# A change to a kernel

A Trainium2 kernel in raw Bass. Each change is traced through the code before it is run; then its result is given, and at the end why.

## The inputs

From the reference program:

~~~python
D_MODEL = 1024
BATCH = 1
SEQ = 512
DEPTH = 2
N_MEM = 256
HEAD_DIM = 64
ROPE_DIM = HEAD_DIM // 4
ROPE_THETA = 500000.0
RMS_EPS = 1e-6
N_TOK_HEADS = 12
N_MEM_HEADS = 4
MIX_WIDTH = (N_TOK_HEADS + N_MEM_HEADS) * HEAD_DIM
MEM_Q = N_MEM_HEADS * HEAD_DIM
D_FF = ((8 * D_MODEL // 3 + 255) // 256) * 256
Q_BLOCK = 128
DSA_KV_RANK = 128
DSA_NOPE = HEAD_DIM - ROPE_DIM
IDX_HEADS = 8
IDX_DIM = 64
DSA_TOPK_MAX = 256
DSA_COLS = [N_TOK_HEADS * HEAD_DIM, DSA_KV_RANK, ROPE_DIM,
            IDX_HEADS * IDX_DIM, IDX_DIM, IDX_HEADS, MEM_Q]
NSA_GROUPS = 2
NSA_HPG = N_TOK_HEADS // NSA_GROUPS
CMP_LEN = 32
CMP_STRIDE = 16
CMP_HIDDEN = 128
SLC_LEN = 64
SLC_TOP_MAX = 16
WIN = 512
NSA_Q_BLOCK = 64
FORCE_SCORE = 1e9
NSA_KV = NSA_GROUPS * HEAD_DIM
NSA_COLS = [N_TOK_HEADS * HEAD_DIM, NSA_KV, NSA_KV, NSA_KV, NSA_KV, NSA_KV, NSA_KV,
            N_TOK_HEADS * 3, MEM_Q]
N_A = (DEPTH + 1) // 2
N_B = DEPTH // 2
N_MIXERS = 2
N_GLA_LAYERS = (DEPTH + 1) // 2
def setup_inputs(seed=0):
    out = dict(first_inputs(seed))
    for name, value in second_inputs(seed + 1).items():
        if name != "x":
            out[name + "_2"] = value
    return out
def setup_inputs(seed=0):
    import zlib
    import numpy as np
    out = dict(_drawn_inputs(seed))
    spreads = {}
    factors = {'mem_norm': 8.0,
     'dsa_ckv_norm': 4.453,
     'nsa_cmp_pos_k': 64.0,
     'gla_b_gate_up_2': 8.0,
     'swa_sinks_2': 8.0,
     'ffn_norm': 3.913,
     'nsa_cmp_pos_v': 5.606,
     'nsa_cmp_k_w1': 4.038,
     'nsa_cmp_k_w2': 3.84}
    for name, (base, spread) in spreads.items():
        noise = np.random.default_rng([zlib.crc32(name.encode()), seed]).standard_normal(out[name].shape)
        drawn = base * np.exp(spread * noise) if base else spread * noise
        out[name] = __import__('jax').numpy.asarray(drawn.astype(out[name].dtype))
    for name, factor in factors.items():
        out[name] = (out[name] * factor).astype(out[name].dtype)
    return out
~~~

## The kernel

This version passes the check below. Parts that the changes do not touch are left out, as marked.

~~~python
from collections import namedtuple
from contextlib import ExitStack
import numpy as np
import concourse.bass as bass
from concourse import mybir
F32 = mybir.dt.float32
F32R = mybir.dt.float32r
BF16 = mybir.dt.bfloat16
I32 = mybir.dt.int32
ALU = mybir.AluOpType
ACT = mybir.ActivationFunctionType
AX = mybir.AxisListType
P = 128
SEQ, D, N_MEM, DEPTH = 512, 1024, 256, 2
KT = D // P
# ... lines 16 to 24 left out
GLA_HEADS, GLA_CHUNK = 4, 64
N_CHUNK = SEQ // GLA_CHUNK
GATE_NORM = 16.0
SWA_PAIRS = 8
# ... lines 29 to 31 left out
RING = 4
RAW = 2
AHEAD = RING - 1
# ... lines 35 to 71 left out
        for half in range(2):
# ... lines 73 to 79 left out
JOBS = plan()
# ... lines 81 to 86 left out
JOB, CHUNK, SMALL = {}, {}, {}
_chunks = _small = 0
for _name, _c in JOBS:
    CHUNK[_name], SMALL[_name] = _chunks, _small
# ... lines 91 to 102 left out
AFTER_ADD = ["mlppre0", "mixpre1", "mlppre1"]
# ... lines 104 to 114 left out
FIRST = {
# ... lines 116 to 121 left out
SWA_HEADS = 2 * SWA_PAIRS
# ... lines 123 to 129 left out
def numbered(kind):
    groups, n = [], UNIT0[kind]
    for places in groups_of(kind):
        units, start = [], 0
        for head, qt, branch in places:
            end = start + P * len(key_tiles(kind, qt))
# ... lines 136 to 139 left out
def key_tiles(kind, qt):
    if kind.startswith("mem"):
        return list(range(N_MEM // P))
    if kind == "swa":
        return [qt - 1, qt] if qt else [0]
    return list(range(qt + 1))
SWA_START = [sum(P * len(key_tiles("swa", before)) for before in range(qt)) for qt in range(TT + 1)]
# ... lines 147 to 150 left out
def program(nc, A):
    with ExitStack() as ctx:
# ... lines 153 to 156 left out
        with ExitStack() as s:
# ... lines 158 to 160 left out
            mem_hi = [sb("mem_hi0", [P, KT, N_MEM], F32R, s), mem_hi1]
            mem_lo = [sb("mem_lo0", [P, KT, N_MEM], F32R, s), mem_lo1]
# ... lines 163 to 246 left out
        with ExitStack() as s:
            sq_q = sb("sq_q", [P, KT, SEQ], where=s)
# ... lines 249 to 255 left out
            o_tok2 = sb("o_tok2", [P, TT, D], where=s)
# ... lines 257 to 264 left out
        with ExitStack() as s:
            h_hi = sb("h_hi", [P, KT, SEQ], F32R, s)
            h_lo = sb("h_lo", [P, KT, SEQ], F32R, s)
        with ExitStack() as s:
            prob_groups = sb("prob_groups", [P, 2 * 10 * P], where=s)
            probT_groups = sb("probT_groups", [P, 2 * 10 * P], where=s)
        h_room = sb("h_room", [P, 2 * KT, SEQ])
        tmp = sb("tmp", [P, 2, SEQ])
        sq = sb("sq", [P, 2, SEQ])
# ... lines 274 to 278 left out
        w_lo = sb("w_lo", [P, RING, KT * P], F32R)
# ... lines 280 to 302 left out
        def gains_at(name, k):
            return cols[:, bass.ds(GAINS.index(name) * KT + k, 1)]
        relu_l, weighed, rope_t0 = sq, [sqacc, spare], tmp
        prob, probT = tmp, sq
        bank = [ctx.enter_context(nc.psum_tensor(f"bank{b}", [P, SEQ], F32)) for b in range(8)]
        score_bank, probT_bank, o_bank = bank[2:4] + bank[0:2], bank[4:6], bank[6:8]
        def swa_part(t, head, first, end):
            start = 10 * P * (head % 2)
            return t[:, start + SWA_START[first]:start + SWA_START[end]]
        def swa_scores_bank(qt):
            return (score_bank[0], score_bank[1], of(f"sq{KT - 2}"), of(f"sq{KT - 1}"))[qt]
        def of_unit(t, head, qt):
            n = TT * (head % 2) + qt
            return t[:, n:n + 1]
        def of_head(t, head):
# ... lines 318 to 330 left out
        def concat_of(n):
            return (cat_hi, cat_lo) if n < 2 else (h_hi, h_lo)
# ... lines 333 to 354 left out
        hi_ready, lo_ready = sem("hi_ready"), sem("lo_ready")
# ... lines 356 to 383 left out
        q_rounded, q_split, k_rounded, k_split = sem("q_rounded"), sem("q_split"), sem("k_rounded"), sem("k_split")
        scores_ready, max_ready, probs_ready = sem("scores_ready"), sem("max_ready"), sem("probs_ready")
        masking = sem("masking")
        swa_turned, swa_moved, swa_valued, swa_out = sem("swa_turned"), [sem("swa_moved0"), sem("swa_moved1")], sem("swa_valued"), sem("swa_out")
# ... lines 388 to 392 left out
        cat_rounded, cat_split, first_query_moved = sem("cat_rounded"), sem("cat_split"), sem("first_query_moved")
# ... lines 394 to 412 left out
        def wait_product(eng, name, later=0):
            chunks = dict(JOBS)[name]
            if chunks:
                eng.wait_ge(chunks_used, CHUNK[name] + chunks + later)
            else:
                eng.wait_ge(small_done, SMALL[name] + 1)
# ... lines 419 to 489 left out
        def _(pool):
            def rest(t, per=0, i=0):
                pool.wait_ge(hi_ready, t + 1 + per * i)
                nc.gpsimd.tensor_tensor(w_lo[:, t % RING, :], w_raw[:, t % RAW, :],
                                        w_hi[:, t % RING, :].bitcast(F32), ALU.subtract).then_inc(lo_ready, 1)
            def rests(t, end):
                while t < end and t % RING:
                    rest(t)
                    t += 1
                loops = (end - t) // RING
                if loops:
                    with pool.Fori(0, loops) as i:
                        for u in range(RING):
                            rest(t + u, RING, i)
                for t in range(t + loops * RING, end):
                    rest(t)
# ... lines 506 to 512 left out
            def add_gated(k):
                units = group(1, k)
                head, first, second = units[0].head, units[0].qt, units[2].qt
# ... lines 516 to 528 left out
            def shift_sink(head):
                pool.wait_ge(max_ready, UNIT0["swa"] + TT * (head + 1))
# ... lines 531 to 534 left out
            def rests_behind(name):
                b = AFTER_ADD.index(name)
                def added(k):
                    pool.wait_ge(m_scaled, KT * b + k + 1)
                    nc.gpsimd.tensor_tensor(x[:, k, :], x[:, k, :], tmp[:, ADDED_BY_POOL.index(k), :], ALU.add).then_inc(x_added_by_pool, 1)
                def rest_of(k):
                    pool.wait_ge(gain_made, RESTS_BY_POOL * b + k + 1)
                    nc.gpsimd.tensor_tensor(h_lo[:, k, :], gained[:, k, :], h_hi[:, k, :].bitcast(F32), ALU.subtract).then_inc(post_split[1], 1)
# ... lines 543 to 547 left out
            def norms(start, names):
                for name in names:
                    end = CHUNK[FIRST[name]] + AHEAD
# ... lines 551 to 570 left out
            rests(7, 8)
            for k in range(KT):
                pool.wait_ge(mem_gained, k + 1)
                nc.gpsimd.tensor_tensor(mem_lo[1][:, k, :], memx[:, k, :], mem_hi[1][:, k, :].bitcast(F32), ALU.subtract).then_inc(mem_rest, 1)
            rests(8, 9)
# ... lines 576 to 579 left out
            end = CHUNK["wo0.0"] + AHEAD
            rests(start, end - 1)
            pool.wait_ge(q_split, 2)
# ... lines 583 to 585 left out
            rests(end - 1, end)
            start = end
            end = CHUNK["wo1.0"] + AHEAD
            for pairs, chunk in (((0, 1, 2), "gates"), ((3,), "qmem1.0"), ((4,), "wo1.0"), ((5,), "wo1.1")):
                rests(start, CHUNK[chunk] + 1)
# ... lines 591 to 593 left out
            rests(start, end - 1)
            memory_queries_scaled(1, qmem1, rstd_nsa)
            rests(end - 1, end)
            for k in range(len(groups_of("nsa"))):
# ... lines 598 to 606 stand in the diff
            rests(start, N_CHUNKS)
            for n, k in enumerate(range(BY_PE, KT - 1)):
                pool.wait_ge(m_scaled, KT * len(FOLLOWED) + LAST_ORDER.index(k) + 1)
# ... lines 610 to 613 left out
        def _(pe):
# ... lines 615 to 617 left out
            def chunk_ready(t, per=0, i=0):
                pe.wait_ge(lo_ready, t + 1 + per * i)
            def three(out, w, xs, first, last, swap=False):
                (wh, wl), (xh, xl) = w, xs
                for n, (a, b) in enumerate(((wh, xh), (wh, xl), (wl, xh))):
                    if swap:
                        a, b = b, a
                    r = nc.tensor.matmul(out, a, b, start=first and n == 0, stop=last and n == 2)
                return r
# ... lines 627 to 629 left out
            def two_after_post(names, norm):
                b, tiles = AFTER_ADD.index(norm), [(CHUNK[name], of(name)[:, :]) for name in names]
# ... lines 632 to 662 left out
            def add_scaled(post, k):
                pe.wait_ge(m_scaled, KT * SUMMED.index(post) + LAST_ORDER.index(k) + 1)
                nc.tensor.matmul(x_bank(k), ident[:, :], tmp[:, k % 2, :], start=False, stop=True).then_inc(x_summed, 1)
# ... lines 666 to 677 left out
            def column_tile(name, hs=(h_hi, h_lo), n=SEQ, last=True, norm=None, gla=False):
# ... lines 679 to 681 left out
                for k in range(0 if norm else KT):
                    if gla:
                        pe.wait_ge(go_split, k + 1)
                    r = three(of(name)[:, 0:n], slot(t, k), (hs[0][:, k, :], hs[1][:, k, :]), k == 0, last and k == KT - 1)
                if norm:
                    r = after_norm(of(name)[:, 0:n], t, hs, norm)
                if last:
                    r.then_inc(chunks_used, 1)
            def first_column_tiles():
                t = CHUNK["kx"]
                pe.wait_ge(hi_ready, t + 1)
                for k in range(KT):
                    wh, wl = slot(t, k)
                    rounded("attn0", k)
                    nc.tensor.matmul(of("kx")[:, :], wh, h_hi[:, k, :], start=k == 0, stop=False)
                    if k:
                        normed("attn0", k - 1)
                        nc.tensor.matmul(of("kx")[:, :], slot(t, k - 1)[0], h_lo[:, k - 1, :], start=False, stop=False)
                    if k == 0:
                        chunk_ready(t)
                    nc.tensor.matmul(of("kx")[:, :], wl, h_hi[:, k, :], start=False, stop=False)
                normed("attn0", KT - 1)
                nc.tensor.matmul(of("kx")[:, :], slot(t, KT - 1)[0], h_lo[:, KT - 1, :], start=False, stop=True).then_inc(chunks_used, 1)
                t = CHUNK["qidx0"]
                pe.wait_ge(hi_ready, t + 1)
                for k in range(KT):
                    nc.tensor.matmul(of("qidx0")[:, :], slot(t, k)[0], h_hi[:, k, :], start=k == 0, stop=False)
                    nc.tensor.matmul(of("qidx0")[:, :], slot(t, k)[0], h_lo[:, k, :], start=False, stop=False)
                chunk_ready(t)
# ... lines 711 to 727 stand in the diff
                bank_free(JOB[job])
                if name != "widx":
                    wait_evacuated(pe, name)
# ... lines 731 to 748 left out
            def spread(out, by_token, tiles=TT):
                for a in range(tiles):
# ... lines 751 to 760 left out
            def sum_post(name):
                job, follow, s = f"sum.{name}", name in FOLLOWED, SUMS.index(name)
                bank_free(JOB[job])
                first = name.startswith("mlppost")
# ... lines 765 to 825 left out
            def group_transposes(unit):
                pe.wait_ge(probs_ready, unit.n + 3)
                pe.wait_ge(probT_ready[unit.n % 2], unit.n // 2 + 1)
                weights = in_group(prob_groups, unit)
# ... lines 830 to 833 left out
            def group_values(units):
                if units[0].n >= 8:
                    pe.wait_ge(o_done, units[0].n - 2)
                for place, unit in enumerate(units):
                    pe.wait_ge(probT_ready[unit.n % 2], unit.n // 2 + 2)
                    weights, kts = in_group(probT_groups, unit), key_tiles(unit.kind, unit.qt)
# ... lines 840 to 912 left out
            def swa_scores(head, qt):
                if head:
                    pe.wait_ge(probs_ready, UNIT0["swa"] + TT * (head - 1) + qt + 3)
                if qt == 0:
                    pe.wait_ge(q_split, 2 * 12 + head + 1)
                kts = key_tiles("swa", qt)
                out = swa_scores_bank(qt)[:, 0:P * len(kts)]
                for part, k in enumerate(k_swa):
                    r = nc.tensor.matmul(out, q_swa[:, head, qt * P:(qt + 1) * P], k[:, head // 8, kts[0] * P:(qt + 1) * P],
                                         start=part == 0, stop=part == 1)
                r.then_inc(scores_ready, 1)
            def swa_transposes(head, half):
                pe.wait_ge(probs_ready, UNIT0["swa"] + TT * head + 2 * half + 4)
                if head:
                    pe.wait_ge(swa_moved[half], head)
                for c in range(SWA_START[2 * half], SWA_START[2 * half + 2], P):
                    to = c - SWA_START[2 * half]
                    r = nc.tensor.transpose(probT_bank[half][:, to:to + P], prob_swa[:, head % 2, c:c + P], ident[:, :])
                r.then_inc(swa_turned, 1)
            def swa_values(head):
                if head >= 2:
                    pe.wait_ge(swa_out, head - 1)
                sums = o_bank[head % 2][:, 0:TT * (HD + 1)].rearrange("p (a n) -> p a n", a=TT)
                for qt in range(TT):
                    if qt % 2 == 0:
                        pe.wait_ge(swa_moved[qt // 2], head + 1)
                    weights, kts = swa_part(probT_groups, head, qt, qt + 1), key_tiles("swa", qt)
                    for n, kt in enumerate(kts):
                        for rows in (slice(0, HD), slice(HD, P)):
# ... lines 942 to 974 stand in the diff
                for j in range(2, 4):
                    turn_output(n, prefix, o_tok, j)
                bank_free(JOB[follow])
                chunk_ready(t)
                for k in range(KT):
                    pe.wait_ge(cat_split, KT * n + k + 1)
                    r = three(of(follow)[:, :], slot(t, k), (hs[0][:, k, :], hs[1][:, k, :]), k == 0, k == KT - 1)
                    if k + 4 < KT:
                        turn_output(n, prefix, o_tok, k + 4)
                r.then_inc(chunks_used, 1)
            def turn_output(n, prefix, o_tok, j):
                out = of(f"{prefix}.{j}")
                if n < 2:
                    outputs_there(n, j)
                if j >= 4:
                    pe.wait_ge(cat_split, KT * n + j - 3)
                for a in range(TT):
                    r = nc.tensor.transpose(out[:, a * P:(a + 1) * P], o_tok[:, a, j * P:(j + 1) * P], ident[:, :])
                r.then_inc(small_done, 1)
            def up(prefix, tiles, norm):
                n0, t0 = JOB[f"{prefix}.0"], CHUNK[f"{prefix}.0"]
                def products(u, i=0):
                    bank_free(n0 + u, 4, i)
                    chunk_ready(t0 + u, 4, i)
                    out = bank[(n0 + u) % 2][:, :]
                    for k in range(KT):
                        r = three(out, slot(t0 + u, k), (h_hi[:, k, :], h_lo[:, k, :]), k == 0, k == KT - 1)
# ... lines 1002 to 1009 left out
            def up_late(prefix, tiles, norm):
# ... lines 1011 to 1019 left out
                after_norm(tile(0), t0, (h_hi, h_lo), norm).then_inc(chunks_used, 1)
# ... lines 1021 to 1060 left out
            def turn(name):
                wait_evacuated(pe, name)
                nc.tensor.matmul(turned_bank(name)[:, :], perm[:, :], rope_tile(name)[0], start=True, stop=True).then_inc(turned, 1)
# ... lines 1064 to 1078 left out
            turn("qidx3")
# ... lines 1080 to 1095 left out
            token_tiles("mv0", 2, range(2), (mem_hi[0], mem_lo[0]))
# ... lines 1097 to 1101 left out
            nc.tensor.matmul(of("dsa_k")[:, :], w_uk[:, :], ckv_n[:, :], start=True, stop=True).then_inc(small_done, 1)
            for a in range(TT):
                r = nc.tensor.matmul(of("dsa_v")[:, a * HD:(a + 1) * HD], ckv_n[:, a * P:(a + 1) * P], w_uv[:, :], start=True, stop=True)
# ... lines 1105 to 1111 stand in the diff
                chunk_ready(t)
                for k in range(KT):
                    if k in middle:
                        query_turn(middle[k])
                    r = three(of(name)[:, :], slot(t, k), (h_hi[:, k, :], h_lo[:, k, :]), k == 0, k == KT - 1)
                r.then_inc(chunks_used, 1)
            def query_turn(j):
                pe.wait_ge(q_crossed, j + 1)
                nc.tensor.matmul(of(f"q0.{j}")[:, :], perm[:, :], tmp[:, j % 2, :], start=False, stop=True, skip_group_check=True).then_inc(q_turned, 1)
# ... lines 1121 to 1127 left out
            pe.wait_ge(q_split, 2)
            filler(6, bank[2])
            wait_evacuated(pe, "mv1")
            pe.wait_ge(k_split, 1)
            pe.wait_ge(q_split, 12)
# ... lines 1133 to 1137 left out
            for l in range(DEPTH):
                if l == 1:
# ... lines 1140 to 1198 left out
                    def first_group_scores(half):
                        if half == 0:
                            pe.wait_ge(cmp_shifted, TOK_HEADS // 2)
                            pe.wait_ge(q_split, 24)
# ... lines 1203 to 1258 left out
            def gla_states(h):
# ... lines 1260 to 1262 left out
                last = N_CHUNK - 1
                if h:
                    pe.wait_ge(state_made, last * h)
                for n in range(last):
                    o = GLA_CHUNK * (n % 2)
                    if n >= 4:
                        pe.wait_ge(state_made, last * h + n - 3)
# ... lines 1270 to 1310 left out
            for l in range(DEPTH):
                if l == 1:
# ... lines 1313 to 1335 left out
                    def third_scores():
                        wait_evacuated(pe, f"sq{KT - 2}")
# ... lines 1338 to 1341 left out
                    wait_evacuated(pe, f"sq{KT - 1}")
# ... lines 1343 to 1366 left out
        def _(act):
            following = [0]
            def split(t, per=0, i=0):
                act.wait_ge(raw_loaded[t % RAW], 16 * (t // RAW + 1) + 16 * per // RAW * i)
                if per or t >= RING:
                    act.wait_ge(chunks_used, t - RING + 1 + per * i)
                nc.scalar.activation(w_hi[:, t % RING, :], w_raw[:, t % RAW, :], ACT.Copy).then_inc(hi_ready, 1)
            def split_ahead(t):
                while following[0] <= min(t + AHEAD, N_CHUNKS - 1):
                    split(following[0])
                    following[0] += 1
            def product(name, c=None):
                n = dict(JOBS)[name]
                if n:
                    split_ahead(CHUNK[name] + n - 1)
                wait_product(act, name)
            def move(name, out, src=None, func=ACT.Copy, **how):
                product(name)
                nc.scalar.activation(out, of(name)[:, 0:SEQ] if src is None else src, func, **how).then_inc(evacuated[JOB[name] % 2], 1)
# ... lines 1386 to 1393 left out
            def round_gained(name):
                b = AFTER_ADD.index(name)
                def rounded(k):
                    wait_added(act, b, k)
                    nc.scalar.activation(h_hi[:, k, :], added_tile(k), ACT.Identity, scale=col(name, k)).then_inc(gain_rounded, 1)
# ... lines 1399 to 1420 left out
            def move_now(name, out, src=None, **how):
                wait_product(act, name)
                nc.scalar.activation(out, of(name)[:, 0:SEQ] if src is None else src, ACT.Copy, **how).then_inc(evacuated[JOB[name] % 2], 1)
# ... lines 1424 to 1451 left out
            def round_queries(kind, j, tile, heads=(0, 1), **how):
                for hh, (part, hi, _) in enumerate(both_heads(kind, j, tile)):
                    if hh not in heads:
                        continue
                    nc.scalar.activation(hi, part, ACT.Copy, **how).then_inc(q_rounded, 1)
# ... lines 1457 to 1459 left out
            def group_exponentials(unit):
# ... lines 1461 to 1463 left out
                weights = in_group(prob_groups, unit)
# ... lines 1465 to 1467 left out
            def group_move(unit):
# ... lines 1469 to 1471 left out
                weights = in_group(probT_groups, unit)
                nc.scalar.activation(weights, probT_bank[unit.n % 2][:, 0:weights.shape[1]], ACT.Copy).then_inc(probT_ready[unit.n % 2], 1)
# ... lines 1474 to 1510 left out
            def swa_exponentials(head, qts):
                for qt in qts:
                    act.wait_ge(max_ready, UNIT0["swa"] + TT * head + qt + 1)
                    if head >= 2:
                        act.wait_ge(swa_turned, 2 * (head - 2) + qt // 2 + 1)
                    weights = prob_swa[:, head % 2, SWA_START[qt]:SWA_START[qt + 1]]
                    nc.scalar.activation(weights, swa_scores_bank(qt)[:, 0:P * len(key_tiles("swa", qt))], ACT.Exp, bias=of_unit(nmax, head, qt),
                                         scale=-1.0).then_inc(probs_ready, 1)
            def swa_move(head, half):
                act.wait_ge(swa_turned, 2 * head + half + 1)
                if head >= 2:
                    act.wait_ge(swa_valued, head - 1)
                weights = swa_part(probT_groups, head, 2 * half, 2 * half + 2)
                columns = SWA_START[2 * half + 2] - SWA_START[2 * half]
                nc.scalar.activation(weights, probT_bank[half][:, 0:columns], ACT.Copy).then_inc(swa_moved[half], 1)
            def sink_exponential(head):
                act.wait_ge(sink_shifted, head + 1)
                if head >= 2:
                    act.wait_ge(swa_out, head - 1)
                nc.scalar.activation(of_head(sinkexp, head), of_head(sink_shift, head), ACT.Exp).then_inc(sink_ready, 1)
            def concat(prefix, n):
                hi, _ = concat_of(n)
                for j in range(KT):
                    name = f"{prefix}.{j}"
                    product(name)
                    nc.scalar.activation(hi[:, j, :], of(name)[:, :], ACT.Copy).then_inc(cat_rounded, 1)
            def loop(t0, steps, per, body):
                split_ahead(t0 - 1)
# ... lines 1539 to 1542 left out
                if over:
                    last = steps - 1
                    body(last, lambda u: split_ahead(t0 + per * last + u))
            def up_gated(l):
                t0 = CHUNK[f"up{l}.0"]
                def body(i, ahead):
                    for f in range(2):
# ... lines 1550 to 1552 left out
                        nc.scalar.activation(sq[:, f, :], sq[:, f, :], ACT.Silu).then_inc(silu_done, 1)
                        ahead(2 * f + 1)
                        act.wait_ge(act_made, c + 1 + 2 * i)
                        nc.scalar.activation(act_hi[:, bass.ds(2 * i + f, 1), :].rearrange("p a n -> p (a n)"), tmp[:, f, :], ACT.Copy).then_inc(act_rounded, 1)
                loop(t0, FT // 2, 4, body)
            def up_relu(l, half):
                t0, n0 = CHUNK[f"mup{l}{half}.0"], JOB[f"mup{l}{half}.0"]
                c0 = 2 * FT + HALF_FT * (2 * l + half)
                def body(i, ahead):
                    for f in range(4):
# ... lines 1563 to 1565 left out
                        nc.scalar.activation(sq[:, f % 2, :], bank[(n0 + f) % 2][:, :], ACT.Relu).then_inc(relu_done, 1)
                        act.wait_ge(act_made, c0 + f + 1 + 4 * i)
                        nc.scalar.activation(mact_hi[:, bass.ds(4 * i + f, 1), :].rearrange("p a n -> p (a n)"), tmp[:, f % 2, :], ACT.Copy).then_inc(act_rounded, 1)
                loop(t0, HALF_FT // 4, 4, body)
            def down(prefix, per_tile, step, name, src):
                t0, n0 = CHUNK[f"{prefix}.0"], JOB[f"{prefix}.0"]
                def body(i, ahead):
                    for j in range(step):
# ... lines 1574 to 1582 left out
                        nc.scalar.activation(sq[:, j % 2, :], tile, ACT.Square).then_inc(sq_done, 1)
# ... lines 1584 to 1597 left out
            def memory_hi(l):
                for k in range(KT):
                    nc.scalar.activation(mem_hi[l][:, k, :], memx[:, k, :], ACT.Identity, scale=col(f"mem{l}", k)).then_inc(mem_rounded, 1)
# ... lines 1601 to 1617 left out
            for k in range(KT):
                act.wait_ge(x_in[k], 16)
                nc.scalar.activation(h_hi[:, k, :], x[:, k, :], ACT.Identity, scale=col("attn0", k)).then_inc(gain_rounded, 1)
# ... lines 1621 to 1704 left out
            for l in range(DEPTH):
                if l == 1:
# ... lines 1707 to 1716 left out
                    def round_rotated(j):
                        act.wait_ge(roped, 8 + j)
                        round_queries("nsa", j, q1r[:, j % 2, :])
# ... lines 1720 to 1731 left out
                    product("cmp_k")
# ... lines 1733 to 1737 left out
                    product("cmp_v")
# ... lines 1739 to 1742 left out
                    r.then_inc(evacuated[JOB["cmp_v"] % 2], 1)
                    for j in range(4, 6):
                        move(f"q1.{j}", q1[:, j, :], scale=SCALE)
# ... lines 1746 to 1752 stand in the diff
                        r.then_inc(evacuated[JOB[name] % 2], 1)
# ... lines 1754 to 1759 stand in the diff
                    round_rotated(5)
                    move("qmem1.0", qmem1[:, 0, :], scale=SCALE)
                    product("gatesT")
# ... lines 1763 to 1767 left out
                concat(f"cat{l}", l)
                for j in range(KT):
                    split_ahead(CHUNK[f"wo{l}.{j}"])
                    wait_evacuated(act, f"wo{l}.{j}")
                    nc.scalar.activation(h_hi[:, j, :], x[:, j, :], ACT.Identity, scale=col(f"ffn{l}", j)).then_inc(gain_rounded, 1)
# ... lines 1773 to 1779 left out
            split_ahead(CHUNK["gk0"])
# ... lines 1781 to 1797 left out
            def gla_values(h, part):
                name, first = f"gv{h}.{part}", 2 * (part == "b")
# ... lines 1800 to 1819 left out
            for stage, h in GLA_STAGES:
# ... lines 1821 to 1824 left out
                elif stage == "keys":
                    name = f"gket{h}"
                    move(name, k_endT[:, h % 2, :, :], of(name)[:, :].rearrange("p (a n) -> p a n", a=TT))
                elif stage == "outputs":
                    if h:
                        act.wait_ge(go_rooted, h)
                    for a in range(TT):
                        act.wait_ge(go_ready, 2 * h + a // 2 + 1)
                        of_tokens = slice(a % 2 * 2 * P, (a % 2 + 1) * 2 * P)
                        nc.scalar.activation(sq[:, a // 2, of_tokens], go_bank[a // 2][:, of_tokens], ACT.Square,
# ... lines 1835 to 1839 left out
                elif stage == "split":
# ... lines 1841 to 1844 left out
            for l in range(DEPTH):
                if l == 1:
                    split_ahead(CHUNK["sk"])
                    root_late("mixpre1")
                    split_ahead(CHUNK["sv"])
                    act.wait_ge(swa_biased, 1)
                    round_keys(sk[:, :], k_swa[0])
# ... lines 1852 to 1861 stand in the diff
                        if head + 2 < SWA_HEADS:
                            swa_exponentials(head + 2, (0, 1))
                        swa_move(head + 1, 1)
# ... lines 1865 to 1874 stand in the diff
                    split_ahead(CHUNK[f"mix{l}.{j}"])
                    wait_evacuated(act, f"mix{l}.{j}")
                    square(j, f"mixpost{l}", m[:, j, :])
                name = f"mix{l}.{KT - 1}"
                product(name)
# ... lines 1880 to 1899 left out
        def _(dve):
# ... lines 1901 to 1974 left out
            def rest_of_queries(kind, j, tile, heads=(0, 1)):
                dve.wait_ge(q_rounded, 2 * (split_queries(kind)[2] + j) + 2)
                for hh, (part, hi, lo) in enumerate(both_heads(kind, j, tile)):
                    if hh not in heads:
                        continue
                    nc.vector.tensor_tensor(lo, part, hi.bitcast(F32), ALU.subtract).then_inc(q_split, 1)
# ... lines 1981 to 1998 left out
            def group_move(unit):
# ... lines 2000 to 2002 left out
                weights = in_group(probT_groups, unit)
                nc.vector.tensor_copy(weights, probT_bank[unit.n % 2][:, 0:weights.shape[1]]).then_inc(probT_ready[unit.n % 2], 1)
# ... lines 2005 to 2082 left out
            def swa_maximum(head, qt):
                dve.wait_ge(scores_ready, UNIT0["swa"] + TT * head + qt + 1)
                if head >= 2 and qt == 0:
                    dve.wait_ge(sink_shifted, head - 1)
                n = P * len(key_tiles("swa", qt))
                masked_minimum(swa_scores_bank(qt)[:, 0:n], masks_b[:, 2 * P - n:2 * P], nsinks[:, head:head + 1], TT * (head % 2) + qt)
            def swa_output(head):
                sums = o_bank[head % 2][:, 0:TT * (HD + 1)].rearrange("p (a n) -> p a n", a=TT)
                dve.wait_ge(swa_valued, head + 1)
                dve.wait_ge(sink_ready, head + 1)
                nc.vector.tensor_tensor(of_head(oscale, head), sums[:, :, HD], of_head(sinkexp, head), ALU.add).then_inc(sum_ready, 1)
                dve.wait_ge(sum_ready, head + 1)
                nc.vector.reciprocal(of_head(rinv, head), of_head(oscale, head)).then_inc(rinv_ready, 1)
# ... lines 2096 to 2104 stand in the diff
            def rest_late(name, k):
                dve.wait_ge(gain_rounded, KT * GAINED.index(name) + k + 1)
                nc.vector.scalar_tensor_tensor(h_lo[:, k, :], x[:, k, :], col(name, k), h_hi[:, k, :].bitcast(F32),
# ... lines 2108 to 2113 left out
            def up_gated(l):
                n0, t0 = JOB[f"up{l}.0"], CHUNK[f"up{l}.0"]
                with dve.Fori(0, FT // 2) as i:
                    for f in range(2):
# ... lines 2118 to 2120 left out
                        nc.vector.tensor_tensor(sq[:, f, :], bank[b % 2][:, :], rstd_late[:, :], ALU.mult).then_inc(gate_normed, 1)
# ... lines 2122 to 2124 left out
                        nc.vector.tensor_tensor(tmp[:, f, :], bank[(b + 1) % 2][:, :], rstd_late[:, :], ALU.mult).then_inc(up_normed, 1)
# ... lines 2126 to 2128 left out
                        nc.vector.tensor_tensor(tmp[:, f, :], sq[:, f, :], tmp[:, f, :], ALU.mult).then_inc(act_made, 1)
# ... lines 2130 to 2133 left out
            def up_relu(l, half):
                n0, t0 = JOB[f"mup{l}{half}.0"], CHUNK[f"mup{l}{half}.0"]
                c0, r0 = 2 * FT + HALF_FT * (2 * l + half), HALF_FT * (2 * l + half)
                with dve.Fori(0, HALF_FT // 4) as i:
                    for f in range(4):
                        b = n0 + f
                        dve.wait_ge(relu_done, r0 + f + 1 + 4 * i)
                        nc.vector.tensor_tensor(tmp[:, f % 2, :], sq[:, f % 2, :], bank[b % 2][:, :], ALU.mult).then_inc(act_made, 1)
# ... lines 2142 to 2147 left out
            def down(prefix, per_tile, step_, name, dst, add):
# ... lines 2149 to 2152 left out
                def tiles(i, last=False):
                    for j in range(step_):
# ... lines 2155 to 2170 left out
                        if name == "final":
                            dve.wait_ge(gained_sq_done, j + 1 + step_ * i)
                            dve.wait_ge(gained_sq_added, j + 2 + step_ * i)
                            nc.vector.tensor_tensor(spare[:, :], spare[:, :], tmp[:, j % 2, :], ALU.add).then_inc(gained_sq_added, 1)
# ... lines 2175 to 2247 left out
            def rest_of_rotated(j):
                dve.wait_ge(q_rounded, 2 * j + 2)
                for part, hi, lo in both_heads("dsa", j, of(f"q0.{j}")):
                    nc.vector.scalar_tensor_tensor(lo, part, SCALE, hi.bitcast(F32), ALU.mult, ALU.subtract).then_inc(q_split, 1)
# ... lines 2252 to 2265 left out
            for l in range(DEPTH):
                if l == 1:
                    inverse_late("attn1", rstd_nsa)
                    def compressed_input(name, c):
                        wait_product(dve, name)
                        nc.vector.tensor_tensor(tmp[:, c, :], of(name)[:, :], rstd_nsa[:, :], ALU.mult).then_inc(evacuated[JOB[name] % 2], 1)
# ... lines 2272 to 2336 left out
            def gla_gate(h):
# ... lines 2338 to 2351 left out
                last = cum[:, :, GLA_CHUNK - 1:GLA_CHUNK].to_broadcast([P, N_CHUNK, GLA_CHUNK])
                nc.vector.tensor_tensor(g_end[:, :].rearrange("p (n c) -> p n c", c=GLA_CHUNK), last, cum, ALU.subtract).then_inc(g_diffed, 1)
# ... lines 2354 to 2420 left out
            for l in range(DEPTH):
                if l == 1:
# ... lines 2423 to 2445 left out
                    last = KT - 1
                    for j in range(last):
                        projected(f"sq{j}", j + 2, sq_q[:, j, :], col("swa_b_q", j), SCALE)
                        if 0 < j < last - 1:
# ... lines 2450 to 2458 stand in the diff
                        if head + 2 < SWA_HEADS:
                            for qt in (0, 1):
                                swa_maximum(head + 2, qt)
                        if head >= 0:
                            swa_output(head)
                        if head + 2 < SWA_HEADS:
                            for qt in (2, 3):
# ... lines 2466 to 2476 stand in the diff
                    wait_product(dve, name)
                    if j == KT - 1:
                        dve.wait_ge(sq_done, KT * SUMS.index(f"mixpost{l}") + KT)
# ... lines 2480 to 2487 left out
                def add_normed_before(name):
# ... lines 2489 to 2492 left out
                    def scaled(k):
                        if k in ADDED_BY_POOL:
                            to = tmp[:, ADDED_BY_POOL.index(k), :]
# ... lines 2496 to 2587 left out
        for half in range(2):
# ... lines 2589 to 2596 left out
    half = ROPE // 2
# ... lines 2598 to 2651 left out
~~~

## The check

Each version is built for the chip and then run in the instruction-level simulator with its race detector on. The run must end, and the outputs must be finite and agree with the reference within bounds. A version can fail by a data race, a semaphore race, a deadlock, NaN or inf, wrong values, a read of memory that it has not written, or a refusal by the build. The simulator fills memory that was never written with NaN and refuses most reads of bytes that still belong to an earlier tile.

## Change 1, to the kernel above

~~~diff
--- before.py
+++ after.py
@@ -598,9 +598,7 @@
                 add_gated(k)
             start = norms(end, ["mlppre0", "mixpre1"])
             end = CHUNK["mix1.0"] + AHEAD
-            rests(start, end - 1)
-            pool.wait_ge(q_split, 36)
-            rests(end - 1, end)
+            rests(start, end)
             for head in range(SWA_HEADS):
                 shift_sink(head)
             start = norms(end, ["mlppre1"])
@@ -711,17 +709,29 @@
                 for k in range(KT):
                     r = nc.tensor.matmul(of("qidx0")[:, :], slot(t, k)[1], h_hi[:, k, :], start=False, stop=k == KT - 1)
                 r.then_inc(chunks_used, 1)
-            def token_tiles(name, chunks, tiles, hs=(h_hi, h_lo)):
+            def token_tiles(name, chunks, tiles, hs=(h_hi, h_lo), rests_last=False):
                 t = CHUNK[name]
                 assert t % RING < RING - 1
                 bank_free(JOB[name])
-                chunk_ready(t + 1)
+                if rests_last:
+                    pe.wait_ge(hi_ready, t + 2)
+                else:
+                    chunk_ready(t + 1)
                 for n, a in enumerate(tiles):
                     for k in range(KT):
                         w = [part[:, t % RING:t % RING + 2, k * P:(k + 1) * P] for part in (w_hi, w_lo)]
                         xs = (hs[0][:, k, a * P:(a + 1) * P], hs[1][:, k, a * P:(a + 1) * P])
                         out = of(name)[:, n * 2 * P:(n + 1) * 2 * P].rearrange("p (c n) -> p c n", c=2)
-                        r = three(out, w, xs, k == 0, k == KT - 1, swap=True)
+                        if rests_last:
+                            for x_part in xs:
+                                nc.tensor.matmul(out, x_part, w[0], start=k == 0 and x_part is xs[0], stop=False)
+                        else:
+                            r = three(out, w, xs, k == 0, k == KT - 1, swap=True)
+                    if rests_last:
+                        chunk_ready(t + 1)
+                        for k in range(KT):
+                            r = nc.tensor.matmul(out, hs[0][:, k, a * P:(a + 1) * P], w_lo[:, t % RING:t % RING + 2, k * P:(k + 1) * P],
+                                                 start=False, stop=k == KT - 1)
                 r.then_inc(*((chunks_used, 2) if chunks else (small_done, 1)))
             def to_tokens(name, tile):
                 job = f"{name}T"
@@ -942,33 +952,35 @@
                             r = nc.tensor.matmul(sums[rows, qt, :], weights[:, n * P + rows.start:n * P + rows.stop], sv[:, kt, head // 8, :],
                                                  start=n == 0, stop=n == len(kts) - 1)
                 r.then_inc(swa_valued, 1)
+            def swa_turn(j):
+                pe.wait_ge(swa_out, 2 * j + 2)
+                turn_output(2, "scat", o_tok2, j)
             def swa_round(head):
                 swa_transposes(head + 1, 0)
                 if head + 2 < SWA_HEADS:
                     for qt in (0, 1):
                         swa_scores(head + 2, qt)
                 swa_values(head)
+                if head + 2 == SWA_HEADS:
+                    swa_turn(0)
                 swa_transposes(head + 1, 1)
                 if head + 2 < SWA_HEADS:
                     for qt in (2, 3):
                         swa_scores(head + 2, qt)
             def swa_concat():
                 t = CHUNK["mix1.0"]
-                def turn(j):
-                    pe.wait_ge(swa_out, 2 * j + 2)
-                    turn_output(2, "scat", o_tok2, j)
-                turn(0)
-                turn(1)
+                swa_turn(1)
+                pe.wait_ge(swa_moved[0], SWA_HEADS)
+                swa_turn(2)
                 swa_values(SWA_HEADS - 1)
-                turn(2)
-                turn(3)
+                swa_turn(3)
                 bank_free(JOB["mix1.0"])
                 chunk_ready(t)
                 for k in range(KT):
                     pe.wait_ge(cat_split, KT * 2 + k + 1)
                     r = three(of("mix1.0")[:, :], slot(t, k), (h_hi[:, k, :], h_lo[:, k, :]), k == 0, k == KT - 1)
                     if k + 4 < KT:
-                        turn(k + 4)
+                        swa_turn(k + 4)
                 r.then_inc(chunks_used, 1)
             def concat(n, prefix, kind, units, follow, hs):
                 o_tok, t = output_of(kind), CHUNK[follow]
@@ -1105,7 +1117,7 @@
             r.then_inc(small_done, 1)
             for j in range(2):
                 memory_keys(1, j)
-            token_tiles("mv1", 2, range(2), (mem_hi[1], mem_lo[1]))
+            token_tiles("mv1", 2, range(2), (mem_hi[1], mem_lo[1]), rests_last=True)
             def query_tile(j, middle={}):
                 name = f"q0.{j}"
                 t = CHUNK[name]
@@ -1746,7 +1758,7 @@
                         round_rotated(j - 4)
                     act.wait_ge(inverse_ready, INVERSES.index("inv.attn1") + 1)
                     def values(name, first):
-                        product(name)
+                        wait_product(act, name)
                         for n in range(2):
                             src = of(name)[:, n * 2 * P:(n + 1) * 2 * P].rearrange("p (b n) -> p b n", b=4)
                             r = nc.scalar.activation(v_nsa[:, first + n, :, 0:HD], src, ACT.Identity, scale=inv_root[:, first + n:first + n + 1])
@@ -1754,6 +1766,7 @@
                     values("vsw.a", 0)
                     round_rotated(2)
                     values("vsw.b", 2)
+                    split_ahead(CHUNK["vsw.b"] + 1)
                     round_rotated(3)
                     move("gates", diag[:, :], scale=-1.0)
                     round_rotated(4)
@@ -1852,10 +1865,9 @@
                     split_ahead(CHUNK["sq0"])
                     move("svT", sv[:, :, :, 0:HD], of("svT")[:, :].rearrange("p (a l n) -> p a l n", a=TT, l=2))
                     for j in range(KT - 1):
-                        split_ahead(CHUNK[f"sq{j}"])
+                        split_ahead(CHUNK[f"sq{j + 1}"])
                         act.wait_ge(swa_biased, j + 3)
                         round_queries("swa", j, sq_q[:, j, :])
-                    split_ahead(CHUNK[f"sq{KT - 1}"])
                     swa_exponentials(0, range(TT))
                     for head in range(-1, SWA_HEADS - 1):
                         swa_move(head + 1, 0)
@@ -1865,10 +1877,9 @@
                         if head + 2 < SWA_HEADS:
                             swa_exponentials(head + 2, (2, 3))
                         sink_exponential(head + 1)
-                        if head == 0:
+                        if head in (1, 3):
                             act.wait_ge(swa_biased, KT + 2)
-                            round_queries("swa", KT - 1, sq_q[:, KT - 1, :])
-                    act.wait_ge(swa_valued, SWA_HEADS)
+                            round_queries("swa", KT - 1, sq_q[:, KT - 1, :], [head // 2])
                     concat("scat", 2)
                 call(ACT.Sqrt)
                 for j in range(KT - 1):
@@ -2096,9 +2107,9 @@
                 dve.wait_ge(rinv_ready, INVERTED + head + 1)
                 inverse = of_head(rinv, head).unsqueeze(2).to_broadcast([P, TT, HD])
                 nc.vector.tensor_tensor(o_tok2[:, :, head * HD:head * HD + HD], sums[:, :, 0:HD], inverse, ALU.mult).then_inc(swa_out, 1)
-            def concat(prefix, n):
+            def concat(prefix, n, js=range(KT)):
                 hi, lo = concat_of(n)
-                for j in range(KT):
+                for j in js:
                     name = f"{prefix}.{j}"
                     dve.wait_ge(cat_rounded, KT * n + j + 1)
                     nc.vector.tensor_tensor(lo[:, j, :], of(name)[:, :], hi[:, j, :].bitcast(F32), ALU.subtract).then_inc(cat_split, 1)
@@ -2450,9 +2461,7 @@
                             rest_of_queries("swa", j - 1, sq_q[:, j - 1, :])
                     swa_maximum(0, 0)
                     swa_maximum(0, 1)
-                    rest_of_queries("swa", last - 2, sq_q[:, last - 2, :], [0])
                     swa_maximum(0, 2)
-                    rest_of_queries("swa", last - 2, sq_q[:, last - 2, :], [1])
                     scaled_by_root(f"sq{last}", sq_q[:, last, :])
                     swa_maximum(0, 3)
                     for head in range(-1, SWA_HEADS):
@@ -2466,11 +2475,12 @@
                                 swa_maximum(head + 2, qt)
                         if head == -1:
                             biased(last + 2, sq_q[:, last, :], col("swa_b_q", last), SCALE)
-                        elif head in (0, 1):
-                            rest_of_queries("swa", last - 1, sq_q[:, last - 1, :], [head])
-                        elif head in (2, 3):
-                            rest_of_queries("swa", last, sq_q[:, last, :], [head - 2])
-                    concat("scat", 2)
+                        elif head < 6:
+                            j = last - 2 + head // 2
+                            rest_of_queries("swa", j, sq_q[:, j, :], [head % 2])
+                        elif head == SWA_HEADS - 2:
+                            concat("scat", 2, range(2))
+                    concat("scat", 2, range(2, KT))
                 zero_sum(f"mixpost{l}")
                 for j in range(KT):
                     name = f"mix{l}.{j}"
~~~

### Trace

1. Hunks in order:
- Pool: `pool.wait_ge(q_split, 36)` goes; `rests(start, end)` runs whole (w_lo, lo_ready).
- PE `token_tiles`: a `rests_last` mode, w_hi products first (hi_ready, lo_ready, one PSUM bank).
- PE sliding-window part: `swa_turn(0)` moves into `swa_round(14)`, `swa_turn(2)` ahead of `swa_values(15)` (o_tok2, scat banks, small_done, swa_moved).
- PE: `mv1` uses `rests_last`.
- ACT `values`: `product` becomes `wait_product`; `split_ahead(CHUNK["vsw.b"] + 1)` comes later.
- ACT queries: splits one tile earlier, tile 7 rounded at heads 1 and 3; `act.wait_ge(swa_valued, SWA_HEADS)` removed before `concat("scat", 2)`.
- DVE `concat` takes `js`; query rests for tiles 5 to 7 move to heads 0 to 5; `concat("scat", 2, range(2))` runs at head 14.

2. Pool. Does the removed wait protect w_lo? `rest(t)` waits `hi_ready >= t + 1`, and ACT's `split(t)` waits `chunks_used >= t - RING + 1` before that increment. The slot's last reader is therefore done before `rest` writes it. The wait is not needed for this memory.

3. `rests_last`. With `swap`, the old products are (xh, wh), (xl, wh), (xh, wl). The new ones are the same, with wl last. Start holds only for k = 0 and `x_part is xs[0]`; stop holds for k = 7 of the last pass. Tile n = 1 starts after tile n = 0 has finished its sum, so clearing the bank's bits harms nothing. w_hi of chunks t and t+1 is there at `hi_ready >= t + 2`; w_lo is there after `chunk_ready(t + 1)`. mem_hi[1] and mem_lo[1] are already operands of `memory_keys(1, j)` ahead on PE, whose own waits are left out. Nothing printed fails here.

4. `values`. Can ACT wait for chunks it never split? `move("q1.5", ...)` splits through CHUNK["q1.5"] + 3. The plan lines are left out, so the place of vsw in it is not printed. For vsw.b, the old call's furthest split is chunk t + 4, which waits `chunks_used >= t + 1`, reached only by earlier chunks plus one of vsw.b's own two. If vsw.b consumes two chunks in one increment, that split could not precede its product anyway. If the earlier splits already reach t + 1, the postponement costs no needed chunk; no cycle is shown.

5. Query rests. After `0 < j < last - 1`, tiles 0 to 4 are done: q_split = 24 + 10 = 34. Heads 0 and 1 make 35 and 36, heads 2 and 3 make 38, heads 4 and 5 make 40. Score head 10 needs 35 and is issued in `swa_round(8)`; head 14 needs 39 and is issued in `swa_round(12)`. Both are in time. Tile 7 waits q_rounded 2 * (12 + 7) + 2 = 40 with 12 earlier tiles; ACT finishes that at the end of head 3, before the DVE needs it at head 4. ACT's head 3 needs maxima of head 5 and `swa_out >= 3`, both from DVE trips before head 4. This closes without a cycle.

6. The early split. At j = 6, `split_ahead(CHUNK["sq7"])` ends at sq7 + 3, which waits `chunks_used >= sq7`, that is, sq6 finished. PE's sq6 needs an earlier bank evacuated by a DVE trip that waits on earlier PE products and earlier ACT roundings. Closed.

7. `swa_turn(0)` in `swa_round(14)`. Which bank does scat.0 take? The body of `of` is left out. Turns j >= 4 wait on `cat_split` of j - 4, so four banks rotate; the new wait `swa_moved[0] >= 16` before turn 2 fits probT_bank[0], which would put turns 0 and 1 on banks 2 and 3. On that reading `swa_transposes(15, 0)` has already waited for the exponentials of qt 0 and 1. It stays an inference, and no fault is shown. `swa_out >= 2` covers heads 0 and 1 in o_tok2.

8. Now the destination of the early concat. `concat_of(2)` gives `(h_hi, h_lo)`. Those are allocated in one `with ExitStack() as s`, which ends; the next block then allocates `prob_groups` and `probT_groups`; then `h_room` takes `[P, 2 * KT, SEQ]`. The blocks share one base. Per partition:
- h_hi: 8 * 512 * 4 = 16384 bytes, 0 to 16384.
- h_lo: 16384 to 32768; tile 0 is 16384 to 18432, tile 1 is 18432 to 20480.
- prob_groups: 2560 * 4 = 10240 bytes, 0 to 10240.
- probT_groups: 10240 to 20480.

9. What still lives in probT_groups at head 14? `swa_part` for head 15 starts at 10 * 128 * 1 = 1280 columns, and SWA_START[4] = 128 + 3 * 256 = 896 columns. Bytes: 10240 + 5120 = 15360 to 15360 + 3584 = 18944. This overlaps h_hi tile 7 (14336 to 16384), h_lo tile 0 fully and the first 512 bytes of h_lo tile 1.

10. Is the DVE write of h_lo tile 0 behind PE's `swa_values(15)`? DVE trip 14 does `swa_output(14)`, which waits `swa_valued >= 15`, then `concat("scat", 2, range(2))`, which waits `cat_rounded >= 17`. ACT gives 17 after `product("scat.0")`, a small_done from `swa_turn(0)` in `swa_round(14)`. The ACT queue has by then done `swa_move(15, 1)`, and its wait for swa_valued 16 has been removed. So 17 means the head 15 weights were just written, not that they were read.

11. PE side: after `swa_transposes(15, 1)` come `swa_turn(1)`, the wait `swa_moved[0] >= 16`, `swa_turn(2)`, then `swa_values(15)`, whose increment makes swa_valued 16. None of the DVE's waits for j = 0 or 1 reaches that increment. The DVE's wait for 16 sits in `swa_output(15)`, after the concat. Nor does PE wait for or bar cat_split before `swa_values(15)`. The matmul reads of columns 256 to 767 of head 15's weights and the DVE's `tensor_tensor` write of h_lo tile 0 touch the same bytes with no order. The Trainium skill's big-picture page says engines run in parallel, meet only through semaphores, and that unsynchronised access to the same memory is a hazard.

12. The other overlaps. ACT's h_hi tiles 0 to 4 lie on prob_groups, whose transposes (`group_transposes`) come earlier on PE and are done once `swa_turned` reached 32 for `swa_move(15, 1)`. Tiles 5 and 6 lie on head 14's probT columns (10240 to 13824), read by `swa_values(14)` before turn 0 on PE. Tile 7 waits for scat.7, turned after `swa_values(15)`; the Trainium skill's TensorE page has matmuls complete in program order. Only h_lo tiles 0 and 1 are open.

13. Weighing. The h_lo write is unordered on every schedule, because no chain of waits exists. It would also corrupt head 15's weights if it lands early, but the race detector meets the pair first. No deadlock was found ahead of it. The forecast is a data race in SBUF between DVE's early `concat` and PE's `swa_values(15)`.

Verdict before the run: it fails with a data race (chance of passing: 5 in 100).

### Result

The version failed with a data race.

~~~text
RaceCondition: Single-core race (core 0)
WRITE(h_lo) without proper synchronization with prior op READ(probT_groups) which is PE instruction #9821, but this WRITE is only synchronized with PE instructions through #9808.
Prior Instruction I-9125 :  PE Matmult out=[dt.float32@bank7_set+65:[[512, 64], [1, 65]]] in=[dt.float32@sv_set+195:[[520, 128], [1, 65]], dt.float32@probT_groups_set+1536:[[2560, 128], [1, 64]]] start_tensor_calc=False stop_tensor_calc=True tile_size=(128, 64) tile_position=(0, 0) 
Current Instruction I-16993 : DVE TensorTensor wait:S[cat_rounded]>=17 out=[dt.float32r@h_lo_set:[[4096, 128], [1, 512]]] in=[dt.float32@bank2_set:[[512, 128], [1, 512]], dt.float32@h_hi_set:[[4096, 128], [1, 512]]] op=AluOpType.subtract  update:S[cat_split]++1
~~~

## Trying a fix

Steps 8 to 11 found this fault: DVE instruction I-16993, gated only by `cat_rounded` 17, writes tile 0 of `h_lo`, and PE matmul #9821 of `swa_values(15)` still reads `probT_groups`; DVE is synchronized with PE only through #9808. A repair must put `swa_valued` 16 before both early tiles.

~~~diff
--- before.py
+++ after.py
@@ -2480,4 +2480,5 @@
                             rest_of_queries("swa", j, sq_q[:, j, :], [head % 2])
                         elif head == SWA_HEADS - 2:
+                            dve.wait_ge(swa_valued, SWA_HEADS)
                             concat("scat", 2, range(2))
                     concat("scat", 2, range(2, KT))
~~~

The 16th `swa_valued` increment sits on the last matmul of `swa_values(15)`, so both early `h_lo` tiles now follow its reads. PE reaches that matmul needing only `swa_out` 14 and both `swa_moved` counts at 16, while DVE has already given `swa_out` 15, so the wait closes no cycle. `h_hi` tiles 0 and 1 stay behind `swa_turned` 32. The remaining risk is a second fault in the rearranged queries, banks or value chunks whose lines are left out; it weighs little. Chance of passing: 88 in 100.

The patched version passed the check.

The run confirms that one added wait cures the race, though the patched version was not run on a chip. It gives up overlap of the two early tiles with `swa_values(15)`. "Must" is too strong: turned weights on bytes outside `h_lo` would also do. "Gated only" leaves out the DVE's wait for `swa_valued` 15. "Needing only" is false too: `swa_transposes(15, 1)` first waits on `probs_ready`.

## Why change 1 failed

The rule is that an engine's write into reused memory needs a wait or an explicit drain that reaches the last read of the old contents. It comes from the code's layout and waits. Before the change, the DVE's `swa_output(15)` stood ahead of its concat, and `act.wait_ge(swa_valued, SWA_HEADS)` ahead of ACT's. The Trainium skill's big-picture page calls such unsynchronised access a real hazard, so a chip could get corrupted head 15 weights (not run).

The trace in hindsight. Steps 8 to 11 decided it, with the same pair that the message names. The message settles two inferences: the shared base of step 8, since the read starts at column 1536 of probT_groups, byte 10240 + 4 * 1536 = 16384, where step 8 puts the first byte of h_lo; and scat.0 on bank 2 in step 7, since the write reads bank2. Step 3 (the mem_hi and mem_lo waits), step 4 (the place of the vsw chunks), step 5 (the tile offset 12) and step 6 (what PE's sq6 and the DVE trip before it wait for) rest on left-out lines. The h_lo tile 1 overlap, 512 bytes at j = 1, was not reported separately; in the patched version the added wait stands before both tiles.

To carry over. When a write into reused memory is moved earlier, or a wait before it is dropped, compute the byte ranges of the tensors sharing that base, and check that the write's own waits, or earlier ones on its engine, reach the last read of the old contents.
